# Token mixer, memory cross-attention and gated feed-forward block with RMS normalisation

A Trainium2 kernel in Tile, and a series of changes to it. Each change is traced through the code, then its result is given.

The kernel normalises 1,024 tokens, runs gated-MLP, convolution and recurrent-head mixers, then four cross-attention heads over a memory, then a gated feed-forward part with a three-tap convolution, and a last RMS normalisation. In the large products each fp32 operand is split into a high and a low `F32R` part, and TensorE sums three products of them in PSUM, while ScalarE and VectorE do the splits and evacuations. The feed-forward part forms each 2 by 2 block product from seven products, `P1` to `P7`, one `Unit` per pair of weight tiles: 22 up units and then 8 down units. Operands live in the six `b16` slots of `big` and the one `x16` slot of `opx`; weights pass through `fp`, gate work through `up`, and down sums are added into the DRAM tiles `hd` by accumulating DMAs. Tile derives the semaphores and slot waits from the accesses to each tile, and the pools are opened and closed as a stack of phases.

## The inputs

The reference program's inputs, by name, type and shape:

~~~text
x: float32 [1, 1024, 1024]
mem: float32 [1, 256, 1024]
norm_mix_g: float32 [1, 1024]
w_in: float32 [1, 1024, 2056]
b_igate: float32 [1, 4]
b_fgate: float32 [1, 4]
ln_a_g: float32 [1, 256]
ln_a_b: float32 [1, 256]
w_s: float32 [1, 4, 128, 128]
b_s: float32 [1, 4, 128]
conv_b_w: float32 [1, 31, 256]
conv_b_b: float32 [1, 256]
gn_b_g: float32 [1, 256]
gn_b_b: float32 [1, 256]
conv_c_w: float32 [1, 4, 512]
conv_c_b: float32 [1, 512]
w_q_c: float32 [1, 4, 128, 128]
w_k_c: float32 [1, 4, 128, 128]
w_v_c: float32 [1, 4, 128, 128]
hn_c_g: float32 [1, 512]
skip_c: float32 [1, 512]
w_out: float32 [1, 1024, 1024]
norm_x_g: float32 [1, 1024]
norm_mem_g: float32 [1, 1024]
w_xq: float32 [1, 1024, 1024]
w_xkv: float32 [1, 1024, 2048]
w_xo: float32 [1, 1024, 1024]
norm_ffn_g: float32 [1, 1024]
w_up: float32 [1, 1024, 5632]
conv_f_w: float32 [1, 3, 2816]
conv_f_b: float32 [1, 2816]
w_down: float32 [1, 2816, 1024]
final_g: float32 [1024]
~~~

## The kernel

This version passes the check below. Parts that the changes do not touch are left out, as marked.

~~~python
from contextlib import ExitStack
import concourse.bass as bass
from concourse import mybir
from concourse.masks import make_identity
F32 = mybir.dt.float32
F32R = mybir.dt.float32r
AF = mybir.ActivationFunctionType
ALU = mybir.AluOpType
AX = mybir.AxisListType
PSUM = bass.MemoryType.PSUM
P = 128
D = 1024
KT = D // P
S = 1024
TN = 512
WARM = 11
TB = 512
NB = S // TB
NM = 256
NCH = S // P
HC = 4
NXH = 4
FF = 2816
NFF = FF // P
NCK = 2
NST = 8 * NCK
EPS_RMS = 1e-6
EPS_LN = 1e-5
LATER = 400
OUT_A, OUT_B = 6, 2
T4, T2 = 6, 4
YA, YB, YH = 4, 2, 4
SEQ = [("v",), ("gates",), ("conv", 0), ("conv", 1), ("head", 0), ("head", 1), ("out", 0), ("norm", 0),
       ("head", 2), ("u", 0), ("out", 1), ("out", 2), ("u", 1), ("norm", 1), ("head", 3), ("out", 3)]
TILES = dict(conv=lambda j: [4 + j, 6 + j], v=lambda: [2, 3], head=lambda j: [8 + j], out=lambda j: [12 + j],
             u=lambda j: [j])
XLOAD = [2, 3, 5, 7, 8, 9, 10, 11]
C_MIX, C_X, C_MEM, C_FFN, C_FIN = 0, 8, 16, 24, 32
C_CBW = 40
C_GNG = C_CBW + 62
C_GNB = C_GNG + 2
C_CCW = C_GNB + 2
C_CCB = C_CCW + 16
C_HNG = C_CCB + 4
C_SKIP = C_HNG + 4
C_CBB = C_SKIP + 4
C_CFW = C_CBB + 2
C_CFB = C_CFW + 3 * NFF
C_GATE = C_CFB + NFF
C_LNG = C_GATE + 8
C_LNB = C_LNG + 2
C_BS = C_LNB + 2
C_BM = C_BS + 256
C_SG = C_BM + 8
C_SN = C_SG + 2
C_ALL = C_SN + 4
HALF0, HALF1 = C_CBW, C_CBB
class Stream:
    def __init__(self, nc, pool, srcs, ahead):
        self.nc, self.pool, self.srcs, self.ahead = nc, pool, srcs, ahead
        self.made, self.at = [], 0
        self.raws, self.nraw = pool, 2
    def _issue(self, between=()):
# ... lines 64 to 66 left out
        raw = self.raws.tile([P, 1056], F32, tag="raw", name=f"raw{i}", bufs=self.nraw)
        if self.small(src):
            both = self.side.tile([P, 2, 512], F32R, tag="side", name=f"w{i}", bufs=1)
            hi, lo = both[:, 0], both[:, 1]
        else:
            hi = self.pool.tile([P, 1088], F32R, tag="whi", name=f"whi{i}")
            lo = self.pool.tile([P, 1088], F32R, tag="wlo", name=f"wlo{i}")
# ... lines 74 to 91 left out
    def small(src):
        return len(src.shape) == 3
    def fill(self):
        while len(self.made) < len(self.srcs):
            if sum(not self.small(src) for src in self.srcs[self.at:len(self.made)]) > self.ahead:
                break
            self._issue()
    def next(self):
        self.fill()
        self.at += 1
        return self.made[self.at - 1]
def trunk(ctx, tc, a, outT, outN):
    nc = tc.nc
    mm = nc.tensor.matmul
    V, A, G = nc.vector, nc.scalar, nc.gpsimd
    const = ctx.enter_context(tc.tile_pool(name="const", bufs=1))
    const.tile([P, 24], F32, name="pad")
    big = ctx.enter_context(tc.tile_pool(name="big", bufs=6))
    wstack = ExitStack()
    wst = wstack.enter_context(tc.tile_pool(name="wst", bufs=3))
    mixc = ExitStack()
    mconst = mixc.enter_context(tc.tile_pool(name="mconst", bufs=1))
    pacc = ctx.enter_context(tc.tile_pool(name="pacc", bufs=4, space=PSUM))
    pms = ctx.enter_context(tc.tile_pool(name="pms", bufs=4, space=PSUM))
    dram = ctx.enter_context(tc.tile_pool(name="dram", bufs=1, space=bass.MemoryType.DRAM))
    def acc_ps(name):
        return pacc.tile([P, TB], F32, tag="acc", name=name)
    def ms_ps(name):
        return pms.tile([P, TB], F32, tag="ms", name=name)
    start = ExitStack()
    sp = start.enter_context(tc.tile_pool(name="start", bufs=1))
    cst = const.tile([P, C_ALL], F32, name="cst")
    nc.sync.dma_start(out=cst[:, 0:C_CBW], in_=a["cst"][:, 0:C_CBW])
    memT = sp.tile([P, KT, NM], F32, name="memT")
    msrc = a["memT"].rearrange("(k p) m -> p k m", p=P)
    nc.sync.dma_start(out=memT[:, 0:2], in_=msrc[:, 0:2])
    wsT = mconst.tile([P, 4, P], F32, name="wsT")
    def col(c):
        return cst[:, c:c + 1]
    kvd = dram.tile([16, P, NM], F32, name="kvd")
# ... lines 132 to 143 left out
    st = Stream(nc, wst, srcs, 2)
    def splitg(hi, lo, src, g):
        A.activation(out=hi, in_=src, func=AF.Identity, scale=g)
        V.scalar_tensor_tensor(out=lo, in0=src, scalar=g, in1=hi.bitcast(F32), op0=ALU.mult, op1=ALU.subtract)
    def split(hi, lo, src):
        A.copy(out=hi, in_=src)
        V.tensor_tensor(out=lo, in0=src, in1=hi.bitcast(F32), op=ALU.subtract)
    mhl = (sp.tile([P, KT, NM], F32R, name="mhi"), sp.tile([P, KT, NM], F32R, name="mlo"))
    def split_mem(ks):
        for k in ks:
            splitg(mhl[0][:, k], mhl[1][:, k], memT[:, k], col(C_MEM + k))
    def load_mem(k):
        nc.sync.dma_start(out=memT[:, k:k + 2], in_=msrc[:, k:k + 2])
    st.raws, st.nraw = sp, 4
    ones = const.tile([P, P], F32, name="ones")
# ... lines 159 to 162 left out
    scr = sp.tile([P, 1], F32, name="scr")
# ... lines 164 to 170 left out
    ident = const.tile([P, P], F32, name="ident")
    make_identity(nc, ident)
    onesr = const.tile([P, P], F32R, name="onesr")
    V.tensor_copy(out=onesr, in_=ones)
    mhalf = const.tile([P, 32], F32, name="mhalf")
    V.memset(mhalf, -0.5)
    def mm3(ps, w, x, ws, xs, first, last):
        mm(ps, lhsT=ws(w[0]), rhs=xs(x[0]), start=first, stop=False)
        mm(ps, lhsT=ws(w[0]), rhs=xs(x[1]), start=False, stop=False)
        mm(ps, lhsT=ws(w[1]), rhs=xs(x[0]), start=False, stop=last)
    def gemm(ps, w, x, ks=range(KT)):
        ks = list(ks)
        for i, k in enumerate(ks):
            mm3(ps, w, x, lambda t: t[:, k * P:(k + 1) * P], lambda t: t[:, k, :], i == 0, i == len(ks) - 1)
    def rstd(dst, src, mul, eps, n, pool):
        t = pool.tile([P, 32], F32, tag="rstd", name="rstd", bufs=2)
        V.tensor_scalar(out=t[:, :n], in0=src, scalar1=mul, scalar2=eps, op0=ALU.mult, op1=ALU.add)
        G.tensor_tensor(out=dst, in0=t[:, :n], in1=mhalf[:, :n], op=ALU.pow)
    def sumsq(acc, src, first, pool, eng=G):
        if first:
            A.activation(out=acc, in_=src, func=AF.Square)
        else:
            n = acc.shape[-1]
            sq = pool.tile([P, TB], F32, tag="sq", name="sq", bufs=2)
            A.activation(out=sq[:, :n], in_=src, func=AF.Square)
            eng.tensor_tensor(out=acc, in0=acc, in1=sq[:, :n], op=ALU.add)
    def rms_tok(rs, acc, nt, pool):
        ps = ms_ps("ssq")
        for t in range(nt):
            mm(ps[:, t:t + 1], lhsT=acc[:, t * P:(t + 1) * P], rhs=ones[:, 0:1], start=True, stop=True)
        rstd(rs, ps[:, 0:nt], 1.0 / D, EPS_RMS, nt, pool)
    def rms_bc(dst, rs, nt, pool, tag="sq"):
        rh = pool.tile([P, 4], F32R, tag="rh", name="rh")
        rl = pool.tile([P, 4], F32, tag="rl", name="rl")
# ... lines 205 to 207 left out
        for i, r in enumerate((rh.bitcast(F32), rl)):
            dg = pool.tile([P, 4, P], F32R, tag=tag, name="dg", bufs=2 if tag == "sq" else T2)
# ... lines 210 to 215 left out
    x = [big.tile([P, KT, TB], F32, tag="b16", name=f"x{b}") for b in range(NB)]
    xsrc = a["xT"].rearrange("(k p) t -> p k t", p=P)
    sqm = sp.tile([P, NM], F32, name="sqm")
    for k in range(KT):
        sumsq(sqm, memT[:, k], k == 0, sp)
    rsm = sp.tile([P, 2], F32, name="rsm")
    rsmb = sp.tile([P, NM], F32, name="rsmb")
    rs1 = const.tile([P, NCH], F32, name="rs1")
    rsb = const.tile([P, NB, TB], F32, name="rsb")
    hn = [(big.tile([P, KT, TB], F32R, tag="b16", name=f"h1hi{b}"),
           big.tile([P, KT, TB], F32R, tag="b16", name=f"h1lo{b}")) for b in range(NB)]
    sqx = [sp.tile([P, TB], F32, name=f"sqx{b}") for b in range(NB)]
    wait = []
    for n in range(16):
# ... lines 230 to 239 left out
        def put(n=n, ps=ps):
            kv = rsb[:, n // 2 % 2, n % 2 * NM:(n % 2 + 1) * NM]
            V.tensor_tensor(out=kv, in0=ps[:, :NM], in1=rsmb, op=ALU.mult)
            nc.scalar.dma_start(out=kvd[4 * (n % 8 // 2) + 2 * (n // 8) + n % 2], in_=kv)
        wait.append(put)
        if n == 1:
            rms_tok(rsm, sqm, 2, sp)
# ... lines 247 to 261 left out
    blk64 = mconst.tile([P, P], F32, name="blk64")
# ... lines 263 to 266 left out
    selg = mconst.tile([16, P], F32R, name="selg")
# ... lines 268 to 270 left out
    seln = mconst.tile([64, 4, P], F32R, name="seln")
# ... lines 272 to 277 left out
    mp = mix.enter_context(tc.tile_pool(name="mix", bufs=2))
    def t4(name, bufs=None):
        return mp.tile([P, 1040], F32, tag="t4", name=name, bufs=T4)
    def t2(name):
        return mp.tile([P, TB], F32, tag="t2", name=name, bufs=T2)
# ... lines 283 to 285 left out
    y = [big.tile([P, KT, TB], F32, tag="b16", name=f"y{b}") for b in range(NB)]
    def small(name, n, p=P, bufs=1):
        return mp.tile([p, n], F32, name=name, bufs=bufs)
    emt, atok, wg, dec = small("emt", 32), small("atok", 32), small("wg", 32), small("dec", 32)
    mb = small("mb", 64)
    Mb = mp.tile([64, NCH, P], F32R, name="Mb", bufs=1)
    def blockrows(dst, src):
        n = src.shape[0]
        V.tensor_tensor(out=dst, in0=src[:, None, :].to_broadcast([n, NCH, P]),
                        in1=bm[0:n, :, None].to_broadcast([n, NCH, P]), op=ALU.mult)
    gif = small("gif", 64)
    def gating():
# ... lines 298 to 350 left out
        Mh = mp.tile([32, P], F32R, tag="mhgh", name="Mh", bufs=1)
# ... lines 352 to 356 left out
    def flush():
        todo, deferred[:] = deferred[:], []
        for f in todo:
            f()
    def staged(gen):
        def step():
            try:
                next(gen)
            except StopIteration:
                return
            deferred.append(step)
        step()
    def ztile(evac):
        w = st.next()
        for b in range(NB):
            ps = acc_ps("z")
            gemm(ps, w, hn[b])
            evac(b, ps)
            flush()
    def scaled(dst, b, ps):
        V.tensor_tensor(out=dst, in0=ps, in1=rsb[:, b], op=ALU.mult)
    def silu2(dst, u, th):
        V.scalar_tensor_tensor(out=dst, in0=th, scalar=1.0, in1=u, op0=ALU.add, op1=ALU.mult)
    def head(j):
        r0 = 8 * j
        wqkv = mp.tile([P, 3, P], F32, tag="wqkv", name="wqkv", bufs=2)
# ... lines 383 to 385 left out
        def qk():
            ps = ms_ps("qk")
            mm(ps[:, 0:P], lhsT=wqkv[:, 0], rhs=wqkv[:, 1], start=True, stop=True)
            A.activation(out=wqkv[:, 0], in_=ps[:, 0:P], func=AF.Copy, scale=float(P) ** -0.5)
# ... lines 390 to 423 left out
        def oc_evac(b, ps):
            bs = slice(b * TB, (b + 1) * TB)
            scaled(oc[:, bs], b, ps)
            A.activation(out=oc[:, bs], in_=oc[:, bs], func=AF.Tanh, scale=0.5)
# ... lines 428 to 456 left out
        st6 = mp.tile([P, NCH, 6], F32, tag="st6", name="st6")
        mv = mp.tile([P, NCH, 2], F32, tag="mv", name="mv")
        C = None
        for g0, g1 in ((0, 3), (3, 6), (6, 8)):
# ... lines 461 to 467 left out
            for c in range(g0, g1):
# ... lines 469 to 471 left out
                if c < NCH - 1:
                    Cn = mp.tile([P, 129], F32, tag="C", name="C", bufs=3)
# ... lines 474 to 478 left out
                    C = Cn
# ... lines 480 to 484 left out
    def head_out(j, oc, oc_evac, num3, mv):
        r0 = 8 * j
        ztile(oc_evac)
        dm = mp.tile([P, NCH], F32, tag="dm", name="dm")
# ... lines 489 to 492 left out
        vr = mp.tile([P, NCH], F32, tag="vr", name="vr")
        V.tensor_tensor(out=vr, in0=mv[:, :, 1], in1=dm, op=ALU.mult)
        V.tensor_tensor(out=vr, in0=vr, in1=dm, op=ALU.mult)
        rr = mp.tile([P, NCH], F32, tag="rr", name="rr")
        rstd(rr, vr, 1.0, EPS_LN, NCH, mp)
        V.tensor_tensor(out=rr, in0=rr, in1=dm, op=ALU.mult)
        mr = mp.tile([P, NCH], F32, tag="mr", name="mr")
# ... lines 500 to 503 left out
        def finish_head():
            for _ in range(YH):
                yield
            for b in range(NB):
                ps = ms_ps("hT")
                for c in range(4):
                    nc.tensor.transpose(ps[:, c * P:(c + 1) * P], num3[:, 4 * b + c, 0:P], ident)
                yj = y[b][:, 4 + j]
                A.activation(out=yj, in_=yj, func=AF.Copy, scale=col(C_SKIP + j))
                V.scalar_tensor_tensor(out=yj, in0=ps, scalar=col(C_HNG + j), in1=yj, op0=ALU.mult, op1=ALU.add)
                V.scalar_tensor_tensor(out=yj, in0=oc[:, b * TB:(b + 1) * TB], scalar=1.0, in1=yj,
                                       op0=ALU.add, op1=ALU.mult)
        staged(finish_head())
    gv = mp.tile([P, 2, NCH], F32, name="gv", bufs=1)
    gr = small("gr", 16)
    grT = small("grT", P, 16)
    geo = mp.tile([P, 2, 16], F32, name="geo", bufs=1)
# ... lines 521 to 524 left out
    def cb(name):
        return mp.tile([P, 1056], F32, tag="cb", name=name, bufs=4)
    def pairs(v):
        return v.rearrange("p (m e) -> p m e", e=2)
    def conv_b(j):
        at = cb("a")
        yp = cb("yp")
        X = [yp[:, 0:528], yp[:, 528:1056]]
# ... lines 533 to 535 left out
        def g_evac(b, ps):
            th = t2("gth")
            scaled(th, b, ps)
            A.activation(out=th, in_=th, func=AF.Tanh, scale=0.5)
            silu2(yp.rearrange("p (e m) -> p m e", e=2)[:, 15 + b * 256:15 + (b + 1) * 256],
                  pairs(at[:, b * TB:(b + 1) * TB]), pairs(th))
# ... lines 542 to 546 left out
        u = [pairs(y[b][:, 2 + j]) for b in range(NB)]
        def taps(dst, src, ws, first=None):
            for i, wk in enumerate(ws):
                if i == 0 and first is None:
                    V.tensor_scalar(out=dst, in0=src[:, 0:TB], scalar1=wk, scalar2=None, op0=ALU.mult)
                else:
                    V.scalar_tensor_tensor(out=dst, in0=src[:, i:i + TB], scalar=wk, in1=dst, op0=ALU.mult,
                                           op1=ALU.subtract if i == 0 else ALU.add)
# ... lines 555 to 568 left out
    def conv_b_out(j):
        def mean(b):
            u = y[b][:, 2 + j]
            ps = ms_ps("gnm")
            mm(ps, lhsT=blk64, rhs=u, start=True, stop=True)
            V.tensor_tensor(out=u, in0=u, in1=ps, op=ALU.subtract)
            sq = mp.tile([P, TB], F32, tag="tb", name="gsq", bufs=1)
            A.activation(out=sq, in_=u, func=AF.Square)
            return sq
        def var(b, sq):
            ps = ms_ps("gnv")
            for c in range(4):
                mm(ps[:, 2 * c:2 * c + 2], lhsT=sq[:, c * P:(c + 1) * P], rhs=blk64[:, 0:P:64], start=True, stop=True)
            V.tensor_copy(out=gv[:, :, 4 * b:4 * b + 4], in_=ps[:, 0:8].rearrange("p (c g) -> p g c", g=2))
        def finish_b():
# ... lines 584 to 593 left out
            gh = mp.tile([32, P], F32R, tag="mhgh", name="gh", bufs=1)[0:16]
# ... lines 595 to 597 left out
            for src in (gh.bitcast(F32), grT):
                g = mp.tile([P, 1040], F32R, tag="t4", name="Gb", bufs=T4)[0:16, 0:S]
# ... lines 600 to 603 left out
            for b in range(NB):
# ... lines 605 to 610 left out
                th = mp.tile([P, TB], F32, tag="tb", name="bth", bufs=1)
# ... lines 612 to 615 left out
    def gmlp():
        vt = [t4("vt0"), t4("vt1")]
        vt4 = [v[:, 0:1024].rearrange("p (c d) -> p c d", c=4) for v in vt]
        st6 = mp.tile([P, NCH, 6], F32, tag="st6", name="st6")
        mv = mp.tile([P, NCH, 2], F32, tag="mv", name="mv")
        wv2 = [st.next() for _ in range(2)]
        def bcast():
            yield
            for b in range(NB):
                rms_bc(rsb[:, b], rs1[:, 4 * b:4 * b + 4], 4, mp, "t2")
                yield
# ... lines 627 to 643 left out
        rv = mp.tile([P, NCH], F32, tag="rr", name="rv")
# ... lines 645 to 648 left out
        bs2 = mp.tile([P, 2, P], F32, name="bs2", bufs=1)
# ... lines 650 to 656 left out
        def spatial(b):
            for j in range(2):
                ps = ms_ps("sT")
                for c in range(4):
                    for i in range(2):
                        h = 2 * j + i
                        mm(ps[64 * i:64 * i + 64, c * P:(c + 1) * P], lhsT=vt4[b][:, c, 64 * h:64 * h + 64],
                           rhs=wsT[:, h], start=True, stop=True)
                V.scalar_tensor_tensor(out=y[b][:, j].rearrange("p (c t) -> p c t", c=4),
                                       in0=ps.rearrange("p (c t) -> p c t", c=4),
                                       scalar=col(C_LNG + j), in1=bs2[:, None, j].to_broadcast([P, 4, P]),
                                       op0=ALU.mult, op1=ALU.add)
        def finish_a():
            for _ in range(YA):
                yield
            for b in range(NB):
                spatial(b)
                yield
        staged(finish_a())
    def gmlp_out(j, b, ps):
        t = t2("gl")
        scaled(t, b, ps)
        A.activation(out=t, in_=t, func=AF.Gelu)
        V.tensor_tensor(out=y[b][:, j], in0=t, in1=y[b][:, j], op=ALU.mult)
    made = {}
    def make_head(j):
        made[j] = head(j)
# ... lines 684 to 692 left out
    ap = att.enter_context(tc.tile_pool(name="att", bufs=2))
    st.side = ap
    def new_hl(name, b):
        return (big.tile([P, KT, TB], F32R, tag="b16", name=f"{name}hi{b}"),
                big.tile([P, KT, TB], F32R, tag="b16", name=f"{name}lo{b}"))
    def resid(b, n, ps, s=slice(0, TB)):
        V.tensor_tensor(out=h[b][:, n, s], in0=h[b][:, n, s], in1=ps, op=ALU.add)
    def sq_tile(pool, name):
        return pool.tile([P, TB], F32, tag="sqa", name=name, bufs=2)
    korder = [6, 1, 0, 2, 4, 5, 7, 3]
    rs2 = const.tile([P, NCH], F32, name="rs2")
    rsn = const.tile([P, NCH], F32, name="rsn")
    yhl, h, h2 = [], [], []
    def split_y(b, i):
        k = korder[i]
        split(yhl[b][0][:, k], yhl[b][1][:, k], y[b][:, k])
    def split_h(b, n):
        splitg(h2[b][0][:, n], h2[b][1][:, n], h[b][:, n], col(C_X + n))
    def make_A(hd):
        kT = st.next()
        At = (ap.tile([P, KT, NM], F32R, tag="Ahi", name=f"Ahi{hd}", bufs=1),
              ap.tile([P, KT, NM], F32R, tag="Alo", name=f"Alo{hd}", bufs=1))
# ... lines 715 to 724 left out
    def make_B(hd):
        vT = st.next()
        Bt = (ap.tile([P, 2, D], F32R, tag="Bhi", name=f"Bhi{hd}", bufs=1),
              ap.tile([P, 2, D], F32R, tag="Blo", name=f"Blo{hd}", bufs=1))
# ... lines 729 to 742 left out
    def load_h(b, n):
        nc.sync.dma_start(out=h[b][:, n], in_=xsrc[:, n, b * TB:(b + 1) * TB])
    h.append(big.tile([P, KT, TB], F32, tag="b16", name="h0"))
    yhl.append(new_hl("y", 1))
    def scales2(b, sqa):
        bs = slice(4 * b, 4 * b + 4)
        rms_tok(rs2[:, bs], sqa, 4, ap)
        V.tensor_scalar(out=rsn[:, bs], in0=rs2[:, bs], scalar1=-1.0 / 16, scalar2=None, op0=ALU.mult)
        V.tensor_scalar(out=rs2[:, bs], in0=rs2[:, bs], scalar1=1.0 / 16, scalar2=None, op0=ALU.mult)
    sq2 = []
    for b in range(NB):
        sq2.append(sq_tile(ap, f"sq2{b}"))
        for n in range(KT):
# ... lines 756 to 771 left out
            else:
                split_h(0, n)
        h2.append(new_hl(f"h2{b}", b))
        if b == 0:
            h.append(big.tile([P, KT, TB], F32, tag="b16", name="h1"))
# ... lines 777 to 779 left out
    def catch_up():
        todo, pending[:] = pending[:], []
        for f in todo:
            f()
    def scores(b, At, hook=None):
        pT = (ap.tile([P, 2, TB], F32R, tag="phi", name="phi"), ap.tile([P, 2, TB], F32R, tag="plo", name="plo"))
        pt = []
        for t2 in range(2):
            ps = acc_ps("s")
            for i in range(2):
                t = 2 * t2 + i
                for k in range(KT):
                    mm3(ps[:, i * NM:(i + 1) * NM], h2[b], At, lambda v: v[:, k, t * P:(t + 1) * P],
                        lambda v: v[:, k, :], k == 0, k == KT - 1)
            if t2 == 0 and hook is not None:
                hook()
            catch_up()
            ps3 = ps.rearrange("p (i m) -> p i m", i=2)
            mx = ap.tile([P, 2], F32, tag="mx", name="mx")
            V.tensor_reduce(out=mx, in_=ps3, axis=AX.X, op=ALU.max)
            V.tensor_tensor(out=mx, in0=mx, in1=rsn[:, 4 * b + 2 * t2:4 * b + 2 * t2 + 2], op=ALU.mult)
            pr = ap.tile([P, 2, NM], F32, tag="pr", name="pr")
            sm = ap.tile([P, 2], F32, tag="sm", name="sm")
# ... lines 803 to 807 left out
            for i in range(2):
                V.tensor_scalar(out=pr[:, i], in0=pr[:, i], scalar1=sm[:, i:i + 1], scalar2=None, op0=ALU.mult)
            def turn(t2=t2, pr=pr):
                if t2 == 0:
                    pt.extend([ms_ps("pt0"), ms_ps("pt1")])
                for i in range(2):
                    for m in range(2):
                        t = 2 * t2 + i
                        nc.tensor.transpose(pt[m][:, t * P:(t + 1) * P], pr[:, i, m * P:(m + 1) * P], ident)
                if t2 == 1:
                    for m in range(2):
                        split(pT[0][:, m], pT[1][:, m], pt[m])
            pending.append(turn)
        return pT
    def att_out(b, Bt, pT, last=None, hook=None):
        for n in range(KT):
            if n in (1, 7):
                catch_up()
            if n == 5 and hook is not None:
                hook()
            ps = acc_ps("ao")
            for m in range(2):
                mm3(ps, Bt, pT, lambda t: t[:, m, n * P:(n + 1) * P], lambda t: t[:, m, :], m == 0, m == 1)
            resid(b, n, ps)
            if last is not None:
                last(b, n)
    pT = [scores(0, At), scores(1, At, lambda: scales2(1, sq2[1]))]
    for hd in range(1, NXH):
        An = make_A(hd)
        catch_up()
        npT = []
        for b in range(NB):
            att_out(b, Bt, pT[b])
            npT.append(scores(b, An))
        Bt = make_B(hd)
        pT = npT
    hd = [[dram.tile([P, TB], F32, name=f"hd{b}{n}") for n in range(KT)] for b in range(NB)]
    sq3 = [rsb[:, b] for b in range(NB)]
    rs3 = const.tile([P, NCH], F32, name="rs3")
    def scales3(b, pool, queue):
        bs = slice(4 * b, 4 * b + 4)
        rms_tok(rs3[:, bs], sq3[b], 4, pool)
        queue.append(lambda: rms_bc(rsb[:, b], rs3[:, bs], 4, pool))
    def last(b, n):
        nc.sync.dma_start(out=hd[b][n], in_=h[b][:, n])
        sumsq(sq3[b], h[b][:, n], n == 0, ap)
    for b in range(NB):
        att_out(b, Bt, pT[b], last, (lambda: scales3(0, ap, pending)) if b == 1 else None)
    catch_up()
    scales3(1, ap, pending)
    catch_up()
    att.close()
    wstack.close()
    ffn = ExitStack()
    opx = ffn.enter_context(tc.tile_pool(name="opx", bufs=1, reuse_waits="tile"))
    fp = ffn.enter_context(tc.tile_pool(name="ffn", bufs=2, reuse_waits="tile"))
    rs4 = const.tile([P, 4], F32, name="rs4")
    HB = TB
    W2 = dict(P1=("A", 0), P2=("A", 1), P6=("S", 0), P5=("S", 1), P7=("R", 0), P3=("R", 1), P4=("Z", 0))
    BANK = dict(P1="X", P2="X", P6="Y", P7="Y", P4="Y", P5="Z", P3="Z")
    def op_tile(name, extra=False):
        t = (opx if extra else big).tile([P, 2, 4, HB], F32R, tag="x16" if extra else "b16", name=name)
        return t[:, 0], t[:, 1]
    def fill_op(op, src, k0=0, k1=4):
        A.copy(out=op[0][:, k0:k1], in_=src)
        V.tensor_tensor(out=op[1][:, k0:k1], in0=src, in1=op[0][:, k0:k1].bitcast(F32), op=ALU.subtract)
    class Unit:
        def __init__(self, name, load, take):
            self.name, self.load, self.take = name, load, take
            self.w, self.ps = {}, {}
        def fetch(self):
            self.raw = [fp.tile([P, 2, HB], F32, tag="raw", name=f"r{self.name}{i}", bufs=3) for i in range(2)]
            for i in range(2):
                self.load(i, self.raw[i])
        def part(self, key, src, n):
            t = fp.tile([P, 2, n, HB], F32R, tag=f"w{n}", name=f"w{key}{self.name}", bufs=4 if n == 2 else 1)
            A.copy(out=t[:, 0], in_=src)
            V.tensor_tensor(out=t[:, 1], in0=src, in1=t[:, 0].bitcast(F32), op=ALU.subtract)
            self.w[key] = t
        def prep_a(self):
            self.part("A", self.raw[0], 2)
        def prep_s(self):
            r, v = self.raw
            s = fp.tile([P, 2, HB], F32, tag="s", name="s")
            V.tensor_tensor(out=s[:, 1], in0=v[:, 0], in1=v[:, 1], op=ALU.add)
            V.tensor_tensor(out=s[:, 0], in0=s[:, 1], in1=r[:, 0], op=ALU.subtract)
            self.part("S", s, 2)
            self.s = s
        def prep_r(self):
            r, v = self.raw
            s = fp.tile([P, 2, HB], F32, tag="s", name="s")
            V.tensor_tensor(out=s[:, 0], in0=r[:, 0], in1=v[:, 0], op=ALU.subtract)
            V.tensor_tensor(out=s[:, 1], in0=r[:, 1], in1=self.s[:, 0], op=ALU.subtract)
            self.part("R", s, 2)
        def prep_z(self):
            self.part("Z", self.raw[1][:, 1:2], 1)
        def prod(self, p, op):
            bank = BANK[p]
            first = p in ("P1", "P6", "P5")
            if first:
                self.ps[bank] = ms_ps(f"{bank}{self.name}") if bank == "Z" else acc_ps(f"{bank}{self.name}")
            ps = self.ps[bank]
            key, i = W2[p]
            w = self.w[key][:, :, i]
            n = op[0].shape[1]
            for k in range(n):
                for j, (wi, xi) in enumerate(((0, 0), (0, 1), (1, 0))):
                    mm(ps, lhsT=w[:, wi, k * P:(k + 1) * P], rhs=op[xi][:, k], start=first and k == 0 and j == 0,
                       stop=k == n - 1 and j == 2, skip_group_check=True)
            self.take(self, p)
    def u_tile(name):
        return fp.tile([P, HB], F32, tag="u", name=name, bufs=4)
    def sums(u, p, c11, c12, c21, c22):
        ps = u.ps[BANK[p]]
        if p == "P1":
            u.p1 = u_tile("p1")
            A.copy(out=u.p1, in_=ps)
        elif p == "P6":
            u.u2 = u_tile("u2")
            V.tensor_tensor(out=u.u2, in0=u.p1, in1=ps, op=ALU.add)
        elif p == "P7":
            u.u3 = u_tile("u3")
            V.tensor_tensor(out=u.u3, in0=u.p1, in1=ps, op=ALU.add)
            V.tensor_tensor(out=c22(), in0=u.u3, in1=u.ps["Z"], op=ALU.add)
        elif p == "P2" and c11 is not None:
            A.copy(out=c11(), in_=ps)
        elif p == "P4":
            V.tensor_tensor(out=c21(), in0=u.p1, in1=ps, op=ALU.add)
        elif p == "P3":
            V.tensor_tensor(out=c12(), in0=u.u2, in1=ps, op=ALU.add)
    ORDER = ["P1", "P6", "P5", "P7", "P2", "P4", "P3"]
    ups = ExitStack()
    up = ups.enter_context(tc.tile_pool(name="up", bufs=2, reuse_waits="tile"))
    gp = up.tile([P, 2 + S], F32, name="gp", bufs=1)
    G.memset(gp[:, 0:2], 0.0)
    gd = [{p: dram.tile([P, 4, HB], F32, name=f"gd{c}{p}") for p in ORDER} for c in range(NCK)]
    gr = [dram.tile([P, S], F32, name=f"gr{f}") for f in range(NST, NFF)]
    gate = {}
    def glu(f):
        cv = up.tile([P, S], F32, tag="cv", name="cv")
        A.activation(out=cv, in_=gp[:, 0:S], func=AF.Identity, scale=col(C_CFW + 3 * f), bias=col(C_CFB + f))
        for k in (1, 2):
            V.scalar_tensor_tensor(out=cv, in0=gp[:, k:k + S], scalar=col(C_CFW + 3 * f + k), in1=cv,
                                   op0=ALU.mult, op1=ALU.add)
        A.activation(out=cv, in_=cv, func=AF.Gelu)
        V.tensor_tensor(out=cv, in0=cv, in1=gate[f], op=ALU.mult)
        if f >= NST:
            nc.sync.dma_start(out=gr[f - NST], in_=cv)
            return
        gate[f] = cv
        if f % 2 == 1:
            c, m = f // 8, f % 8 // 2
            b11, b12 = gate[f - 1][:, 0:HB], gate[f - 1][:, HB:]
            b21, b22 = cv[:, 0:HB], cv[:, HB:]
            def put(p, t):
                nc.sync.dma_start(out=gd[c][p][:, m], in_=t)
            def t_tile(name):
                return up.tile([P, HB], F32, tag="t", name=name, bufs=3)
            put("P1", b11)
            put("P2", b21)
            put("P3", b22)
            t1, t2 = t_tile("t1"), t_tile("t2")
            V.tensor_tensor(out=t1, in0=b12, in1=b11, op=ALU.subtract)
            V.tensor_tensor(out=t2, in0=b22, in1=t1, op=ALU.subtract)
            put("P5", t1)
            put("P6", t2)
            t4 = t_tile("t4")
            V.tensor_tensor(out=t4, in0=b21, in1=t2, op=ALU.subtract)
            put("P4", t4)
            t3 = t_tile("t3")
            V.tensor_tensor(out=t3, in0=b22, in1=b12, op=ALU.subtract)
            put("P7", t3)
    def up_unit(f):
        def load(i, raw):
            nc.sync.dma_start(out=raw.rearrange("p a b -> p (a b)"), in_=a["w_up"][f + i * NFF])
        def val():
            if f not in gate:
                gate[f] = up.tile([P, S], F32, tag="val", name="val", bufs=1)
            return gate[f]
        def take(u, p):
            sums(u, p, None if f == 1 else lambda: gp[:, 2:2 + HB], lambda: gp[:, 2 + HB:2 + S], lambda: val()[:, 0:HB],
                 lambda: val()[:, HB:S])
            if p == "P3":
                glu(f)
        return Unit(f"u{f}", load, take)
    units = [up_unit(f) for f in range(NFF)]
    def norm(b, n):
        V.scalar_tensor_tensor(out=h[b][:, n], in0=h[b][:, n], scalar=col(C_FFN + n), in1=rsb[:, b],
                               op0=ALU.mult, op1=ALU.mult)
    def tsub(out, x, y):
        V.tensor_tensor(out=out, in0=x, in1=y, op=ALU.subtract)
    ops = {}
    units[0].fetch()
    units[0].prep_a()
    units[0].prep_s()
    units[0].prep_r()
    units[0].prep_z()
    units[1].fetch()
    units[1].prep_a()
    halves = ((0, 2), (2, 4))
    lo4, hi4 = slice(0, 4), slice(4, 8)
    ops["P1"], ops["P2"] = op_tile("oB11"), op_tile("oB21")
    for q, p in ((0, "P1"), (4, "P2")):
        for k0, k1 in halves:
            for n in range(q + k0, q + k1):
                norm(0, n)
            fill_op(ops[p], h[0][:, q + k0:q + k1], k0, k1)
    for p in ("P1", "P2"):
        for u in units[0:2]:
            u.prod(p, ops[p])
    ops["P5"] = op_tile("oT1")
    for k0, k1 in halves:
        for n in range(k0, k1):
            norm(1, n)
        tsub(h[0][:, k0:k1], h[1][:, k0:k1], h[0][:, k0:k1])
        fill_op(ops["P5"], h[0][:, k0:k1], k0, k1)
    units[1].prep_s()
    for u in units[0:2]:
        u.prod("P5", ops["P5"])
    ops["P3"], ops["P6"] = op_tile("oB22"), op_tile("oT2", True)
    for k0, k1 in halves:
        for n in range(4 + k0, 4 + k1):
            norm(1, n)
        fill_op(ops["P3"], h[1][:, 4 + k0:4 + k1], k0, k1)
        tsub(h[1][:, k0:k1], h[1][:, 4 + k0:4 + k1], h[1][:, k0:k1])
        tsub(h[1][:, 4 + k0:4 + k1], h[1][:, 4 + k0:4 + k1], h[0][:, k0:k1])
        fill_op(ops["P6"], h[1][:, 4 + k0:4 + k1], k0, k1)
    t4s = []
    for k0, k1 in halves:
        t4 = up.tile([P, 2, HB], F32, tag="cv", name="t4")
        tsub(t4, h[0][:, 4 + k0:4 + k1], h[1][:, 4 + k0:4 + k1])
        t4s.append(t4)
    ops["P7"] = op_tile("oT3")
    for k0, k1 in halves:
        fill_op(ops["P7"], h[1][:, k0:k1], k0, k1)
    ops["P4"] = op_tile("oT4")
    for (k0, k1), t4 in zip(halves, t4s):
        fill_op(ops["P4"], t4, k0, k1)
    u0, u1 = units[0:2]
    u0.prod("P6", ops["P6"])
    u1.prep_r()
    u0.prod("P7", ops["P7"])
    u1.prep_z()
    units[2].fetch()
    units[2].prep_a()
    u0.prod("P4", ops["P4"])
    u1.prod("P6", ops["P6"])
    u0.prod("P3", ops["P3"])
    A.copy(out=gp[:, 2:2 + HB], in_=u1.ps["X"])
    units[2].prep_s()
    u1.prod("P7", ops["P7"])
    units[2].prep_r()
    units[2].prep_z()
    u1.prod("P4", ops["P4"])
    u1.prod("P3", ops["P3"])
    def run(u, nxt, ops, hooks={}):
        for p in ORDER:
            u.prod(p, ops[p])
            if nxt is not None:
                if p == "P1":
                    nxt.fetch()
                    nxt.prep_a()
                elif p == "P5":
                    nxt.prep_s()
                elif p == "P2":
                    nxt.prep_r()
                elif p == "P4":
                    nxt.prep_z()
            if p in hooks:
                hooks[p]()
    def down_unit(c, j):
        def load(i, raw):
            nc.sync.dma_start(out=raw.rearrange("p a b -> p (a b)"), in_=a["w_dn"][c, j + 4 * i])
        def take(u, p):
            made = {}
            def out(b, n):
                def f():
                    made[b, n] = dn.tile([P, HB], F32, tag="c", name="c", bufs=3)
                    return made[b, n]
                return f
            sums(u, p, out(0, j), out(1, j), out(0, j + 4), out(1, j + 4))
            for (b, n), t in made.items():
                G.dma_start(out=hd[b][n], in_=t, accum_op=ALU.add)
        return Unit(f"d{c}{j}", load, take)
    dunits = [down_unit(c, j) for c in range(NCK) for j in range(4)]
    def part_in(hi, lo, src):
        nc.sync.dma_start(out=lo.bitcast(F32), in_=src)
        def part():
            A.copy(out=hi, in_=lo.bitcast(F32))
            V.tensor_tensor(out=lo, in0=lo.bitcast(F32), in1=hi.bitcast(F32), op=ALU.subtract)
        return part
    loaded = []
    def behind(n):
        while len(loaded) > n:
            loaded.pop(0)()
    def refill(c, new):
        def hook(p):
            def f():
                new[p] = op_tile(f"g{c}{p}", p == "P6")
                loaded.append(part_in(*new[p], gd[c][p]))
                behind(2)
            return f
        return {p: hook(p) for p in ORDER}
    for f in range(2, NFF - 1):
        run(units[f], units[f + 1], ops)
    nops = {}
    run(units[NFF - 1], dunits[0], ops, refill(0, nops))
    ups.close()
    fin = ExitStack()
    fw = fin.enter_context(tc.tile_pool(name="fw", bufs=2, reuse_waits="tile"))
    dns = ExitStack()
    dn = dns.enter_context(tc.tile_pool(name="dn", bufs=2, reuse_waits="tile"))
    ws, gts, wraw = [], [], []
    NR = NFF - NST
    def w_in_last():
        raw = fp.tile([P, 2, HB], F32, tag="raw", name="rw", bufs=3)
        w1 = raw.rearrange("p a b -> p (a b)")
        i = len(wraw)
        nc.sync.dma_start(out=w1, in_=a["w_down"][NST + i])
        wraw.append(w1)
    def w_part():
        i = len(ws)
        t = (fw if i < 2 else fp).tile([P, 2, 2, HB], F32R, tag="w2", name="wf", bufs=2 if i < 2 else 4)
        w = t.rearrange("p a b c -> p a (b c)")
        A.copy(out=w[:, 0], in_=wraw[i])
        V.tensor_tensor(out=w[:, 1], in0=wraw[i], in1=w[:, 0].bitcast(F32), op=ALU.subtract)
        ws.append((w[:, 0], w[:, 1]))
    def g_in_last(n=1):
        gt = big.tile([P, 2, 2, S], F32R, tag="b16", name="gt")
        for i in range(2):
            loaded.append(part_in(gt[:, 0, i], gt[:, 1, i], gr[2 * len(gts) + i]))
        gts.append((gt[:, 0], gt[:, 1]))
    tail = dict(P1=lambda: (g_in_last(), w_in_last(), w_in_last()), P6=lambda: (w_part(), w_part(), w_in_last()),
                P5=lambda: (g_in_last(), w_in_last(), behind(2)), P7=lambda: (g_in_last(), w_part(), w_in_last()),
                P2=lambda: (behind(2), w_part()), P4=lambda: (w_part(), w_in_last()), P3=lambda: (behind(0), w_part()))
    for c in range(NCK):
        ops, nops = nops, {}
        for j in range(4):
            i = 4 * c + j
            hooks = {p: lambda: behind(1) for p in ("P1", "P6")} | dict(P5=lambda: behind(0)) if j == 0 else {}
            if j == 3:
                hooks = refill(c + 1, nops) if c + 1 < NCK else tail
            run(dunits[i], dunits[i + 1] if i + 1 < len(dunits) else None, ops, hooks)
    dns.close()
    fe = fin.enter_context(tc.tile_pool(name="fin", bufs=2, reuse_waits="tile"))
    h = [big.tile([P, KT, TB], F32, tag="b16", name=f"hf{b}") for b in range(NB)]
    for b in range(NB):
        for n in range(KT):
            nc.sync.dma_start(out=h[b][:, n], in_=hd[b][n])
    later = []
    def take_up():
        todo, later[:] = later[:], []
        for f in todo:
            f()
    def finish(sqa):
        rms_tok(rs4, sqa, 4, fe)
        o = big.tile([P, KT, TB], F32, tag="b16", name="o")
        def write():
            ps = rms_bc(None, rs4, 4, fe)
            for n in range(KT):
                V.scalar_tensor_tensor(out=o[:, n], in0=h[0][:, n], scalar=col(C_FIN + n), in1=ps,
                                       op0=ALU.mult, op1=ALU.mult)
                nc.sync.dma_start(out=outT[n * P:(n + 1) * P], in_=o[:, n])
        later.append(write)
    sqa = fe.tile([P, TB], F32, name="sqf", bufs=1)
    for q in range(2):
        pss = [(acc_ps if n % 2 else ms_ps)("d") for n in range(4)]
        for i, w in enumerate(ws):
            for n in range(4):
                m = 4 * q + n
                mm3(pss[n], w, gts[i // 2], lambda t: t[:, m * P:(m + 1) * P], lambda t: t[:, i % 2, 0:TB],
                    i == 0, i == NR - 1)
        for n in range(4):
            resid(0, 4 * q + n, pss[n])
            sumsq(sqa, h[0][:, 4 * q + n], q + n == 0, fe)
    gfin = fp.tile([P, 2, HB], F32, tag="raw", name="gfin", bufs=3).rearrange("p a b -> p (a b)")
    nc.sync.dma_start(out=gfin, in_=a["gfin"])
    ht = opx.tile([P, 4, D], F32, tag="x16", name="ht")
    later.append(lambda: finish(sqa))
    for i in range(4):
        for f in range(2):
            ps = ms_ps("ht")
            for c in range(4):
                nc.tensor.transpose(ps[:, c * P:(c + 1) * P], h[1][:, 4 * f + c, i * P:(i + 1) * P], ident)
            A.copy(out=ht[:, i, f * TB:(f + 1) * TB], in_=ps)
    for i in range(4):
        t = TB + i * P
        ss = fe.tile([P, 5], F32, tag="ss", name="ss")
        cuts = [0, 512, 1024] if i < 3 else [0, 512, 768, 1024]
        for f, (f0, f1) in enumerate(zip(cuts, cuts[1:])):
            ps = acc_ps("dn")[:, 0:f1 - f0]
            for j, w in enumerate(ws):
                mm3(ps, gts[j // 2], w, lambda v: v[:, j % 2, t:t + P], lambda v: v[:, f0:f1], j == 0, j == NR - 1)
            hs = ht[:, i, f0:f1]
            V.tensor_tensor(out=hs, in0=hs, in1=ps, op=ALU.add)
            sq = u_tile("sqn")
            A.activation(out=sq[:, 0:f1 - f0], in_=hs, func=AF.Square, accum_out=ss[:, f:f + 1])
            V.tensor_scalar(out=ss[:, 3:4], in0=ss[:, f:f + 1], scalar1=1.0 / D,
                            scalar2=EPS_RMS if f == 0 else ss[:, 3:4], op0=ALU.mult, op1=ALU.add)
            if f == 0:
                V.tensor_tensor(out=hs, in0=hs, in1=gfin[:, f0:f1], op=ALU.mult)
# ... lines 1209 to 1211 left out
        A.activation(out=h0, in_=h0, func=AF.Copy, scale=ss[:, 4:5])
        nc.sync.dma_start(out=outN[i * P:(i + 1) * P, 0:TB], in_=h0)
        V.scalar_tensor_tensor(out=h1, in0=h1, scalar=ss[:, 4:5], in1=gfin[:, TB:D], op0=ALU.mult, op1=ALU.mult)
        nc.sync.dma_start(out=outN[i * P:(i + 1) * P, TB:D], in_=h1)
    fin.close()
    ffn.close()
def lay_out(inp):
    import numpy as np
    f = {k: np.asarray(v) for k, v in inp.items()}
    o = {}
    def cols(v):
        return v.reshape(-1, P).T
    def ntiles(w):
        k, n = w.shape
        return np.ascontiguousarray(w.reshape(k // P, P, n // P, P).transpose(2, 1, 0, 3)).reshape(n // P, P, k)
    def full(v):
        return np.broadcast_to(v, (P,) + v.shape).reshape(P, -1)
# ... lines 1229 to 1238 left out
    o["w_xo"] = np.ascontiguousarray(f["w_xo"][0]).reshape(8, P, D)
    o["w_down"] = np.ascontiguousarray(f["w_down"][0]).reshape(NFF, P, D)
    o["w_dn"] = np.ascontiguousarray(
        f["w_down"][0][:NST * P].reshape(NCK, 4, 2, P, KT, P).transpose(0, 4, 3, 2, 1, 5)).reshape(NCK, KT, P, D)
# ... lines 1243 to 1265 left out
def kernel(**inputs):
# ... lines 1267 to 1272 left out
    args = {k: nc.dram_tensor(k, v.shape, mybir.dt.from_np(v.dtype), kind="ExternalInput").ap()
            for k, v in arrays.items()}
    outT = nc.dram_tensor("outT", (D, S - TN), F32, kind="ExternalOutput").ap()
    outN = nc.dram_tensor("outN", (TN, D), F32, kind="ExternalOutput").ap()
# ... lines 1277 to 1283 left out
~~~

## The check

Each version is built for the chip and then run in the instruction-level simulator with its race detector on. The run must end, and the outputs must be finite and agree with the reference within bounds. A version can fail by a data race (a PSUM bank conflict among them), a semaphore race, a deadlock, NaN or inf, wrong values, a read of memory that it has not written, or a refusal by the build. The simulator fills memory that was never written with NaN and refuses most reads of bytes that still belong to an earlier tile. Tile gives a tile its slot at its first write; tiles of one tag take their slots in the order in which the code first writes them, while other ready work may be reordered; a deadlock over slots is found when the kernel is built.

## Change 1, to the kernel above

~~~diff
--- before.py
+++ after.py
@@ -859,8 +859,8 @@
     att.close()
     wstack.close()
     ffn = ExitStack()
-    opx = ffn.enter_context(tc.tile_pool(name="opx", bufs=1, reuse_waits="tile"))
-    fp = ffn.enter_context(tc.tile_pool(name="ffn", bufs=2, reuse_waits="tile"))
+    opx = ffn.enter_context(tc.tile_pool(name="opx", bufs=1))
+    fp = ffn.enter_context(tc.tile_pool(name="ffn", bufs=2))
     rs4 = const.tile([P, 4], F32, name="rs4")
     HB = TB
     W2 = dict(P1=("A", 0), P2=("A", 1), P6=("S", 0), P5=("S", 1), P7=("R", 0), P3=("R", 1), P4=("Z", 0))
@@ -929,7 +929,7 @@
             u.u3 = u_tile("u3")
             V.tensor_tensor(out=u.u3, in0=u.p1, in1=ps, op=ALU.add)
             V.tensor_tensor(out=c22(), in0=u.u3, in1=u.ps["Z"], op=ALU.add)
-        elif p == "P2" and c11 is not None:
+        elif p == "P2":
             A.copy(out=c11(), in_=ps)
         elif p == "P4":
             V.tensor_tensor(out=c21(), in0=u.p1, in1=ps, op=ALU.add)
@@ -937,7 +937,7 @@
             V.tensor_tensor(out=c12(), in0=u.u2, in1=ps, op=ALU.add)
     ORDER = ["P1", "P6", "P5", "P7", "P2", "P4", "P3"]
     ups = ExitStack()
-    up = ups.enter_context(tc.tile_pool(name="up", bufs=2, reuse_waits="tile"))
+    up = ups.enter_context(tc.tile_pool(name="up", bufs=2))
     gp = up.tile([P, 2 + S], F32, name="gp", bufs=1)
     G.memset(gp[:, 0:2], 0.0)
     gd = [{p: dram.tile([P, 4, HB], F32, name=f"gd{c}{p}") for p in ORDER} for c in range(NCK)]
@@ -985,7 +985,7 @@
                 gate[f] = up.tile([P, S], F32, tag="val", name="val", bufs=1)
             return gate[f]
         def take(u, p):
-            sums(u, p, None if f == 1 else lambda: gp[:, 2:2 + HB], lambda: gp[:, 2 + HB:2 + S], lambda: val()[:, 0:HB],
+            sums(u, p, lambda: gp[:, 2:2 + HB], lambda: gp[:, 2 + HB:2 + S], lambda: val()[:, 0:HB],
                  lambda: val()[:, HB:S])
             if p == "P3":
                 glu(f)
~~~

The change drops `reuse_waits="tile"` from `opx`, `fp` and `up`, and makes every `P2` product copy `c11()` at once, including unit 1's, formerly skipped by `None if f == 1`. Two things are to be checked: whether `gp[:, 2:2 + HB]` holds unit 0's `P2` result when `glu(0)` reads it, and whether first writes into `opx`, `fp` and `up` follow the last accesses of the earlier tiles there.

`for p in ("P1", "P2"):` runs over `units[0:2]`, so unit 0's `P2` is followed directly by unit 1's `P2`. Each ends in `sums` and so in `A.copy(out=c11(), in_=ps)`. `gp` is one tile with `bufs=1`, and both units' `c11()` now return `gp[:, 2:2 + HB]`, columns 2 to 513. Tile keeps the two overlapping writes in code order, so unit 1's sum replaces unit 0's. The next write there, `A.copy(out=gp[:, 2:2 + HB], in_=u1.ps["X"])`, stands below `u0.prod("P3", ops["P3"])`, which has already called `glu(0)`. That call reads `gp[:, 0:S]` and `gp[:, k:k + S]`, so it convolves unit 1's gate for the first 512 tokens.

`att.close()` and `wstack.close()` stand above the three pools, and the closing `catch_up()` stands above both. Reused bytes wait on the earlier tiles' releases, so this place holds.

`glu(0)` multiplies the foreign gate by unit 0's value and keeps it as `gate[0]`. At f = 1 its halves become `b11` and `b12`. The taps of tokens 512 and 513 still reach back to columns 512 and 513, so 128 of the 2,816 hidden channels enter the down products wrong for tokens 0 to 513.

Verdict: it gives wrong values.

Result: the version gave wrong values.

~~~text
output 0 (1, 1024, 1024): relative error 1.671e-01 (under 2e-2 is asked for); farthest at (0, 113, 56): -39.65117645263672 for -6.6813459396362305
~~~

## Change 2, to the kernel above

~~~diff
--- before.py
+++ after.py
@@ -859,8 +859,8 @@
     att.close()
     wstack.close()
     ffn = ExitStack()
-    opx = ffn.enter_context(tc.tile_pool(name="opx", bufs=1, reuse_waits="tile"))
-    fp = ffn.enter_context(tc.tile_pool(name="ffn", bufs=2, reuse_waits="tile"))
+    opx = ffn.enter_context(tc.tile_pool(name="opx", bufs=1))
+    fp = ffn.enter_context(tc.tile_pool(name="ffn", bufs=2))
     rs4 = const.tile([P, 4], F32, name="rs4")
     HB = TB
     W2 = dict(P1=("A", 0), P2=("A", 1), P6=("S", 0), P5=("S", 1), P7=("R", 0), P3=("R", 1), P4=("Z", 0))
@@ -937,7 +937,7 @@
             V.tensor_tensor(out=c12(), in0=u.u2, in1=ps, op=ALU.add)
     ORDER = ["P1", "P6", "P5", "P7", "P2", "P4", "P3"]
     ups = ExitStack()
-    up = ups.enter_context(tc.tile_pool(name="up", bufs=2, reuse_waits="tile"))
+    up = ups.enter_context(tc.tile_pool(name="up", bufs=2))
     gp = up.tile([P, 2 + S], F32, name="gp", bufs=1)
     G.memset(gp[:, 0:2], 0.0)
     gd = [{p: dram.tile([P, 4, HB], F32, name=f"gd{c}{p}") for p in ORDER} for c in range(NCK)]
~~~

The change opens the pools `opx`, `fp` and `up` without `reuse_waits="tile"`, leaving that argument on `fw`, `dn` and `fe`. Two things are to be checked: whether first writes into `opx`, `fp` and `up` follow every access to the `att` and `wst` tiles whose bytes they take, and whether `fw` and `dn` tiles, opened after `ups.close()`, wait for the `up` tiles they overlap without closing a cycle.

The last `att` work stands above the closes. The final `att_out` calls read `Bt` and `pT[b]`, `last` for n above 0 squares `h` into an `ap` tile that `G` adds to `sq3[b]`, and `scales3(1, ap, pending)` is emptied by `catch_up()`. `make_B(hd)` with hd = 3 takes its `st.next()` earlier still. Below the closes, the first writes are the `raw` loads of `units[0].fetch()`, the `G.memset` of `gp` and the `P6` fill of `x16`. A tile's release depends on all its accessors, and a new owner of its bytes waits for it. Dropping the argument takes no accessor away, and the awaited instructions use only tiles made earlier.

`up` is last touched when `run(units[NFF - 1], dunits[0], ops, refill(0, nops))` reaches `glu(21)`, which reads `gp` and `val` and stores `cv` to `gr[5]`. `dn` is first written by `c22()` in `dunits[0]`'s `P7`, and `fw` by `w_part` in `tail`, during `dunits[7]`. Each waits for the accesses to the `up` tiles beneath it, and none of these accesses needs a `dn` or `fw` tile. The waits all point backwards in the code, so no circle closes.

Verdict: it passes the check.

Result: the version passed the check.

## Change 3, to the kernel above

~~~diff
--- before.py
+++ after.py
@@ -937,7 +937,7 @@
             V.tensor_tensor(out=c12(), in0=u.u2, in1=ps, op=ALU.add)
     ORDER = ["P1", "P6", "P5", "P7", "P2", "P4", "P3"]
     ups = ExitStack()
-    up = ups.enter_context(tc.tile_pool(name="up", bufs=2, reuse_waits="tile"))
+    up = ups.enter_context(tc.tile_pool(name="up", bufs=2))
     gp = up.tile([P, 2 + S], F32, name="gp", bufs=1)
     G.memset(gp[:, 0:2], 0.0)
     gd = [{p: dram.tile([P, 4, HB], F32, name=f"gd{c}{p}") for p in ORDER} for c in range(NCK)]
~~~

The change removes `reuse_waits="tile"` from the pool `up` alone, while `opx`, `fp`, `fw`, `dn` and `fe` keep it. Two things are to be checked: whether the first writes of `gp`, `cv`, `val` and `t` in `up` are ordered after all accesses to the closed `att` and `wst` tiles beneath them, and whether `fw` and `dn` tiles wait for the last accesses of the `up` tiles they overlap.

`up` holds `gp` of 1,026 floats, two `cv` and one `val` of 1,024, and three `t` of 512, or 22,536 bytes a partition. `gp` is first written by `G.memset(gp[:, 0:2], 0.0)`, `cv` by `tsub(t4, ...)`, `val` in `u0.prod("P7", ops["P7"])`, and `t` in `glu(1)` under `u1.prod("P3", ops["P3"])`. All four stand below `att.close()` and `wstack.close()`, and the queued `rms_bc` of `scales3(1, ap, pending)` is run by the `catch_up()` above them. Releases are built per tile from all its accessors, so each first write has every earlier access to wait for, and the closed pools' instructions wait on nothing in `up`.

`fw` takes two `w2` of 8,192 bytes and `dn` three `c` of 2,048. Above `ups.close()`, `t` is last stored at f = 15, and `glu(21)` gives the last reads of `gp` and `val` and the store of `cv` to `gr[5]`. `dn` is first written in `dunits[0]`'s `P7`, `fw` in `dunits[7]`'s `P6` hook. The `up` tiles keep their recorded accessors, DMA stores included, so those writes wait for them.

Verdict: it passes the check.

Result: the version passed the check.
